# A change to a kernel

A Trainium2 kernel in Tile. Each change is traced through the code before it is run; then its result is given, and at the end why.

## The inputs

From the reference program:

~~~python
D_MODEL = 1024
BATCH = 1
SEQ = 1024
DEPTH = 2
CTX_LEN = 256
GRID_W = 64
D_MIX = D_MODEL
D_SSD = D_MIX // 2
SSD_HEAD_DIM = 64
SSD_HEADS = D_SSD // SSD_HEAD_DIM
SSD_GROUPS = 2
SSD_HPG = SSD_HEADS // SSD_GROUPS
SSD_STATE = 128
SSD_CONV = 3
SSD_CHUNK = 128
D_S5 = D_MIX - D_SSD
S5_CH = 16
S5_GROUPS = D_S5 // S5_CH
S5_STATE = 64
FFN_CONV = 3
D_FF = 2816
XBC_DIM = D_SSD + 2 * SSD_GROUPS * SSD_STATE
D_PROJ = D_SSD + XBC_DIM + 2 * SSD_HEADS + D_S5
NORM_EPS = 1e-6
kernel_name = 'hybrid_bidir_ssd_s5_flow_block'
~~~

The reference program's inputs, by name, type and shape:

~~~text
x: float32 [1, 1024, 1024]
c: float32 [1, 1024]
ctx: float32 [1, 256, 1024]
c_ctx: float32 [1024]
w_ada: float32 [2, 1024, 6144]
b_ada: float32 [2, 6144]
g_pre_mix: float32 [2, 1024]
g_post_mix: float32 [2, 1024]
g_pre_ffn: float32 [2, 1024]
g_post_ffn: float32 [2, 1024]
w_in: float32 [2, 1024, 2064]
ssd_conv_w: float32 [2, 3, 1024]
ssd_conv_b: float32 [2, 1024]
ssd_dt_bias: float32 [2, 2, 8]
ssd_a_log: float32 [2, 2, 8]
ssd_d: float32 [2, 8]
ssd_norm_g: float32 [2, 512]
s5_a_re: float32 [2, 2, 32, 64]
s5_a_im: float32 [2, 2, 32, 64]
s5_log_dt: float32 [2, 2, 32]
s5_b_re: float32 [2, 32, 64, 16]
s5_b_im: float32 [2, 32, 64, 16]
s5_c_re: float32 [2, 32, 16, 64]
s5_c_im: float32 [2, 32, 16, 64]
s5_d: float32 [2, 512]
s5_glu_w: float32 [2, 512, 512]
s5_glu_b: float32 [2, 512]
w_out: float32 [2, 1024, 1024]
ffn_w_up: float32 [2, 1024, 5632]
ffn_conv_w: float32 [2, 3, 5632]
ffn_conv_b: float32 [2, 5632]
ffn_w_down: float32 [2, 2816, 1024]
~~~

## The kernel

This version passes the check below. Parts that the changes do not touch are left out, as marked.

~~~python
import itertools
import math
from contextlib import ExitStack
import concourse.bass as bass
import concourse.tile as tile
from concourse import mybir
from concourse._compat import with_exitstack
F32 = mybir.dt.float32
F32R = mybir.dt.float32r
I32 = mybir.dt.int32
AF = mybir.ActivationFunctionType
OP = mybir.AluOpType
AX = mybir.AxisListType
P = 128
D = 1024
KT = D // P
SEQ = 1024
CTX = 256
TOK = SEQ + CTX
DEPTH = 2
# ... lines 21 to 27 left out
CA = TOK // 8 + GAP
# ... lines 29 to 34 left out
def dap(t, offset, dims):
    return bass.AP(tensor=t.tensor, offset=t.offset + offset, ap=[list(d) for d in dims])
class Queue:
    def __init__(self, kern, eng):
        self.kern, self.eng, self.last = kern, eng, None
    def __getattr__(self, name):
        f = getattr(self.eng, name)
        def call(*a, **k):
            i = f(*a, **k)
            if self.last is not None:
                self.kern.order(i, self.last)
            self.tail = i
            return i
        return call
class Ahead:
    def __init__(self, todo):
        self.todo, self.ready = list(todo), []
    def fetch(self):
        if self.todo:
            self.ready.append(self.todo.pop(0)())
    def __call__(self, fetch=True):
        if not self.ready:
            self.fetch()
        w = self.ready.pop(0)
# ... lines 59 to 64 stand in the diff
        self.dff = I["ffn_w_down"].shape[1]
        self.pe, self.sp = Queue(self, tc.nc.tensor), Queue(self, tc.nc.sync)
        self.bg, self.fg, self.late, self.flags, self.fgn, self.ytb = [], [], [], set(), 1, 2
        self.hold = None
        self.pause = False
    def pools(self):
        tc, ctx = self.tc, self.ctx
        self.const = ctx.enter_context(tc.tile_pool(name="const", bufs=1))
        self.par = ctx.enter_context(tc.tile_pool(name="par", bufs=2))
        self.tiny = ctx.enter_context(tc.tile_pool(name="tiny", bufs=1))
        self.wp = ctx.enter_context(tc.tile_pool(name="wp", bufs=2))
        self.act = ctx.enter_context(tc.tile_pool(name="act", bufs=1))
        self.units, self.unit_of = list(range(33)), {}
        self.psm = ctx.enter_context(tc.tile_pool(name="psm", bufs=4, space=bass.MemoryType.PSUM))
        self.pss = ctx.enter_context(tc.tile_pool(name="pss", bufs=4, space=bass.MemoryType.PSUM))
        self.dram = ctx.enter_context(tc.tile_pool(name="dram", bufs=1, space=bass.MemoryType.DRAM))
    def pool(self, name, bufs=1, **kw):
        return self.tc.tile_pool(name=name, bufs=bufs, reuse_waits="tile", **kw)
    def tick(self, n=1):
        for _ in range(n):
            late, self.late = self.late, []
            for k, f in late:
                if k:
                    self.late.append((k - 1, f))
                else:
                    f()
            for _ in range(self.fgn):
                while self.fg and next(self.fg[0], StopIteration) is StopIteration:
                    self.fg.pop(0)
            while self.bg and not self.pause:
                it = self.bg.pop(0)
                if next(it, StopIteration) is not StopIteration:
                    self.bg.append(it)
                    break
    def defer(self, k, f):
        self.late.append((k, f))
    def flush(self):
        while self.late:
            k, f = self.late.pop(0)
# ... lines 104 to 108 left out
    def flag(self, name, it):
        self.flags.add(name)
        def run():
            yield from it
# ... lines 113 to 115 left out
        return self.pss.tile([P, 512], F32, name=name, tag="ps")
# ... lines 117 to 133 left out
    def vexp(self, out, x, shape, pool=None):
# ... lines 135 to 150 left out
        s1, s2 = mk("ve_s1", I32), mk("ve_s2", I32)
# ... lines 152 to 154 left out
        v.tensor_scalar(s1, h, 127.0, 8388608.0, op0=OP.add, op1=OP.mult)
        v.tensor_scalar(s2, k, 127.0, 8388608.0, op0=OP.add, op1=OP.mult)
        v.scalar_tensor_tensor(q, q, 1.0, s1.bitcast(F32), op0=OP.add, op1=OP.mult)
        v.tensor_tensor(out, q, s2.bitcast(F32), op=OP.mult)
# ... lines 159 to 196 left out
    def s5_tables(self, l, pool, pa):
        nc, I = self.nc, self.I
        v = nc.vector
        lam = self.par.tile([P, 2, 3, 32], F32, name="lam", bufs=1)
        pw = pool.tile([P, 2, 9, 32], F32, name="pw")
# ... lines 202 to 204 left out
        if True:
            if True:
# ... lines 207 to 217 left out
                step = pa.tile([32, 2], F32, name="step")
# ... lines 219 to 262 left out
                fr = pa.tile([P, 2, 32], F32, name="fr")
# ... lines 264 to 284 left out
        T = dict(lam=lam, wt=self.dram.tile([P, GP, 2, 2, P], F32, name=f"wt{l}"),
# ... lines 286 to 293 left out
    def s5_tabw(self, l, T, par, pool, engs, G=2, nb=2, lag=0):
        nc = self.nc
        pw, nC, bb, dcol = par
        def put(w, e, d):
            for i in range(0, G, 2):
                ps = self.psum()
                for g in range(2):
                    for j in range(2):
                        self.pe.transpose(ps[:, (2 * g + j) * P:(2 * g + j + 1) * P],
                                          w[j][:, i + g].rearrange("p k c -> p (k c)"), self.ident)
                ws = pool.tile([P, 2, 2 * P], F32, name="ws", bufs=3 if lag else 1)
                nc.scalar.copy(ws.rearrange("p g n -> p (g n)"), ps)
                g0 = G * e + i
                self.defer(1, lambda ws=ws, g0=g0: self.sp.dma_start(
                    T["wt"][:, g0:g0 + 2, d].rearrange("p g j n -> p g (j n)"), ws))
# ... lines 309 to 319 left out
    def s5_tabc(self, l, T, par, pool, engs, G=2, nb=2, lag=0):
        nc, v = self.nc, self.nc.vector
        pw, nC, bb, dcol = par
# ... lines 323 to 336 left out
        def put(cc, bd, q, d, e):
            if e == 0:
                st["pk"] = self.psum()
            pk = st["pk"]
            k0 = 1 if d else 0
            for g in range(G):
                i = G * e + g
                for j in range(2):
                    self.pe.matmul(pk[32 * i:32 * i + 32, :P], bd[:, d, j, i].rearrange("p a c -> p (a c)"),
                                   cc[j][:, g, k0:k0 + 8].rearrange("p k c -> p (k c)"),
                                   start=j == 0, stop=j == 1, tile_position=(0, 32 * i))
            if e < 4 // G - 1:
                return
            pkv = pk[:, :P].rearrange("p (k c) -> p k c", c=CH)
            if d == 0:
                kks = st["kks"] = pool.tile([P, 15, CH], F32, name="kks")
                v.tensor_copy(kks[:, 7:15], pkv)
                v.scalar_tensor_tensor(kks[:, 7], self.eye16, dcol[:, q:q + 1], kks[:, 7], op0=OP.mult, op1=OP.add)
            else:
                kks = st["kks"]
                v.tensor_copy(kks[:, 0:7], pkv[:, 0:7])
                v.tensor_tensor(kks[:, 7], pkv[:, 7], kks[:, 7], op=OP.add)
                self.defer(1, lambda: self.sp.dma_start(dap(kk, q * P * 240, [[240, P], [1, 240]]),
                                                        kks.rearrange("p k c -> p (k c)")))
# ... lines 361 to 378 left out
        for _ in range(4 + 4 * lag):
# ... lines 380 to 383 left out
    def s5_inputs(self, T, X, ut, pool):
        nc = self.nc
        nxt = None
        for i in range(9):
            cur, nxt = nxt, []
            if i < 8:
# ... lines 390 to 392 left out
                for g in (2 * i, 2 * i + 1):
                    W = pool.tile([P, 2, 2, P], F32, name="tabW", bufs=3)
# ... lines 395 to 421 left out
        t = pool.tile([P, 2, 4, n], F32, name="sp")
# ... lines 423 to 455 left out
    def s5_save(self, X, xh, d):
        tail = self.sp.tail
# ... lines 458 to 462 left out
    def s5_out(self, T, ut, xh, yd, pool, c0=0):
# ... lines 464 to 466 left out
        for q in range(GP + 2):
            if q < GP:
# ... lines 469 to 475 left out
                H = self.unit(4 * CA).rearrange("p (h d c) -> p h d c", h=2, d=2)
# ... lines 477 to 483 left out
            if q % 4 == 0:
                Y = pool.tile([P, 8, CA], F32, name="Y8")
            r = 2 * (q % 2)
            ps = self.psm.tile([P, 512], F32, name="mm")
# ... lines 488 to 501 left out
    def params(self, l, q):
        nc, I, par = self.nc, self.I, self.par
        v = nc.vector
        pr = self.prs[l] = {}
# ... lines 506 to 515 left out
        ps = self.psum()
# ... lines 517 to 521 left out
        nt = 2 * self.dff // P
        n = 2 * nt
        fc = par.tile([P, 4 * nt], F32, name="fcols")
        fr = [par.tile([P, P], F32, name="frows", tag="rows", bufs=3) for _ in range(2)]
# ... lines 526 to 551 left out
        ps = self.psum()
# ... lines 553 to 557 left out
    def ada(self, l, pr, blocks, n1, ahead, gap=0):
# ... lines 559 to 562 left out
        nb = len(blocks)
        todo = [(i, k) for i in range(nb) for k in range(0, KT, n1)]
        raws, ps = {}, None
        for n in range(len(todo) + ahead):
            if n < len(todo):
                i, k = todo[n]
                if n1 == 1:
                    raw = self.unit(512).unsqueeze(1)
                else:
                    raw = self.wp.tile([P, n1, 512], F32, name="adaw", bufs=1)
# ... lines 573 to 575 left out
            if n >= ahead:
                i, k0 = todo[n - ahead]
                raw = raws.pop(n - ahead)
# ... lines 579 to 591 left out
        ps = self.psum()
# ... lines 593 to 598 left out
    def modvec(self, pr, which, k0=0, k1=KT):
# ... lines 600 to 614 left out
    def split(self, src, nk, n=P, eng=None):
        nc = self.nc
        raw = self.wp.tile([P, KT * P], F32, name="raw")
        hi = self.wp.tile([P, KT * P], F32R, name="whi")
        lo = self.wp.tile([P, KT * P], F32R, name="wlo")
        m = nk * n
        self.sp.last = nc.sync.dma_start(raw[:, :m].rearrange("p (k n) -> p k n", n=n), src)
# ... lines 622 to 625 left out
    def mm3(self, ps, w, a, sl, first=True, last=True):
        mm = self.nc.tensor.matmul
        whi, wlo = w
        for k, (ahi, alo) in enumerate(a):
            mm(ps, whi[:, k], ahi[:, sl], start=first and k == 0, stop=False)
            mm(ps, whi[:, k], alo[:, sl], start=False, stop=False)
            i = mm(ps, wlo[:, k], ahi[:, sl], start=False, stop=last and k == len(a) - 1)
        self.pe.last = i
    def unit(self, n, dt=F32):
        i = self.units.pop(0)
        u = self.act.tile([P, UN], F32, name="unit", tag=f"unit{i}")[:, :n]
        self.unit_of[u.tensor.name] = i
        return u if dt is F32 else u.bitcast(dt)
    def free(self, *ts):
        for t in ts:
            u = self.unit_of.pop(t.tensor.name, None)
            if u is not None:
                self.units.append(u)
    def stats(self, xs, n, pool, bufs=3):
        nc, v = self.nc, self.nc.vector
        tmp = lambda name: pool.tile([P, n], F32, name=name, tag="nt", bufs=bufs)
        acc = tmp("sq")
        nc.scalar.activation(acc, xs[0], AF.Square)
        for x in xs[1:]:
            sq = tmp("sqk")
            nc.scalar.activation(sq, x, AF.Square)
            v.tensor_tensor(acc, acc, sq, op=OP.add)
        nt = n // P
        yield
        ps = self.psum()
        for j in range(nt):
            self.pe.matmul(ps[:, j:j + 1], acc[:, j * P:(j + 1) * P], self.ones[:, 0:1], start=True, stop=True)
        rs = self.tiny.tile([P, 5], F32, name="rs")
        self.rstd(rs[:, :nt], ps[:, :nt], nt, len(xs) * P)
        R = acc
        yield
        for j0 in range(0, nt, 4):
            m = min(4, nt - j0)
# ... lines 664 to 667 left out
            nc.scalar.copy(R[:, j0 * P:(j0 + m) * P], ps[:, :m * P])
        return R
    def segs(self, t0, n):
        c = max(0, min(CTX - t0, n))
        return [(slice(a, b), r) for a, b, r in ((0, c, 1), (c, n, 0)) if a < b]
    def prenorm(self, xs, blk, R, A, B, out, pool, eng=None):
        for k in range(KT):
            out.append(self.split_act(self.normed(xs, k, blk, R, A, B, pool), blk[1], eng))
            yield
    def normed(self, xs, k, blk, R, A, B, pool):
        t0, n, _ = blk
        t = pool.tile([P, n], F32, name="pn_t", tag="nt")
        self.nc.vector.tensor_tensor(t, xs[k], R, op=OP.mult)
        for sl, r in self.segs(t0, n):
            self.nc.scalar.activation(t[:, sl], t[:, sl], AF.Identity, bias=B[:, k, r:r + 1], scale=A[:, k, r:r + 1])
        self.free(xs[k])
        return t
    def halves(self, src, n, out, pool):
        h = n // 2
        v, g = self.nc.vector, self.nc.gpsimd
        lo, hi = slice(0, h), slice(h, n)
        out += [[] for _ in range(7)]
        for k in range(KT // 2):
            b1, b2 = src(k), src(k + 4)
            t12, t34 = self.unit(n), self.unit(n)
            t1, t2, t3, t4 = t12[:, lo], t12[:, hi], t34[:, lo], t34[:, hi]
            g.tensor_tensor(t1, b1[:, hi], b1[:, lo], op=OP.subtract)
            v.tensor_tensor(t3, b2[:, hi], b1[:, hi], op=OP.subtract)
            g.tensor_tensor(t2, b2[:, hi], t1, op=OP.subtract)
            v.tensor_tensor(t4, b2[:, lo], t2, op=OP.subtract)
            for i, t in enumerate((b1[:, lo], t2, t3, t4, t1, b2[:, lo], b2[:, hi])):
                u = self.unit(n, F32R)
                self.nc.scalar.copy(u[:, lo], t)
                (g if i % 2 else v).tensor_tensor(u[:, hi], t, u[:, lo].bitcast(F32), op=OP.subtract)
# ... lines 702 to 735 stand in the diff
        def mul(i):
            ps = self.psm.tile([P, 512], F32, name="mm")[:, :n // 2]
            self.mm3(ps, w[i], b[i], slice(0, n // 2))
# ... lines 739 to 752 stand in the diff
        (eng or self.nc.vector).tensor_tensor(lo, t, hi.bitcast(F32), op=OP.subtract)
        return hi, lo
    def postnorm(self, xs, blk, G, pool, save):
        nc, v = self.nc, self.nc.vector
        t0, n, _ = blk
        R = yield from self.stats(xs, n, pool, self.nb)
        for k in range(KT):
            xk = pool.tile([P, n], F32, name="xk", tag="nt")
            self.sp.dma_start(xk, self.xd[:, k, t0:t0 + n])
            v.tensor_tensor(xs[k], xs[k], R, op=OP.mult)
            for sl, r in self.segs(t0, n):
                v.scalar_tensor_tensor(xs[k][:, sl], xs[k][:, sl], G[:, k, r:r + 1], xk[:, sl], op0=OP.mult, op1=OP.add)
            if save:
                self.sp.dma_start(self.xd[:, k, t0:t0 + n], xs[k])
            yield
    def load_block(self, blk, pool, copy):
        t0, n, _ = blk
        xt = pool.tile([P, KT, HB], F32, name="xt", tag="big", bufs=2)
        T = []
        for j in range(n // P):
            tok = t0 + j * P
            for h in range(2):
                t = self.unit(512)
                src = dap(self.I["ctx"], tok * D + 512 * h, [[D, P], [1, 512]]) if tok < CTX else \
                    dap(self.I["x"], (tok - CTX) * D + 512 * h, [[D, P], [1, 512]])
                self.sp.dma_start(t, src)
                T.append(t)
        yield
        for i, t in enumerate(T):
# ... lines 782 to 785 left out
            self.free(t)
            copy(xt[:, 4 * h:4 * h + 4, j * P:(j + 1) * P], ps.rearrange("p (k t) -> p k t", k=4))
            if h:
                yield
        return [xt[:, k] for k in range(KT)]
    def save_block(self, xs, blk):
        t0, n, _ = blk
        for k in range(KT):
            self.sp.dma_start(self.xd[:, k, t0:t0 + n], xs[k])
    def store_out(self, xs, blk, pool):
        nc = self.nc
        t0, n, _ = blk
        for j in range(n // P):
            for h in range(2):
# ... lines 800 to 802 left out
                ob = pool.tile([P, 512], F32, name="ob", tag="nt")
                nc.scalar.copy(ob, ps)
                self.sp.dma_start(dap(self.out, (t0 - CTX + j * P) * D + h * 512, [[D, P], [1, 512]]), ob)
# ... lines 806 to 810 left out
            ps = self.psm.tile([P, 512], F32, name="mm")[:, :n]
# ... lines 812 to 814 left out
    def proj_first(self, ws, a):
        o = [[(t0, n, self.psm.tile([P, 512], F32, name="mm")[:, :n]) for t0, n in BLK0[0][2]] for _ in ws]
# ... lines 817 to 821 left out
        def it(pieces):
# ... lines 823 to 826 left out
    def proj_u(self, w, H, m, blocks, ut, pool):
# ... lines 828 to 835 left out
        def put():
            for g in range(8):
                self.sp.dma_start(dap(ut, (8 * m + g) * CA, [[NG * CA, CH], [CH * NG * CA, T8], [1, CA]]),
                                  ub[g * CH:(g + 1) * CH])
        self.defer(0, put)
    def split_dt(self, l):
        nc, g = self.nc, self.nc.gpsimd
        raw = self.wp.tile([P, KT, 16], F32, name="rawdt", tag="raw")
        self.sp.last = nc.sync.dma_start(raw, self.win(l, 1536, 16))
# ... lines 845 to 854 left out
        for _, t0, n, ps in self.proj(w, H, parts):
# ... lines 856 to 859 left out
        for _, t0, n, ps in self.proj(w, H, parts):
# ... lines 861 to 890 left out
    def proj_conv(self, W, H, i, parts, xbc, pr, halo, pool, pp, src=None):
# ... lines 892 to 918 left out
    def ssd_pre(self, dtT, pr, cumr, keep, pool, S):
        nc, v = self.nc, self.nc.vector
        W = NCH * 16
# ... lines 922 to 949 left out
        self.after = v.scalar_tensor_tensor(v3(dA), v3(dt), -1.0, pr["ea"][:, None, :].to_broadcast([P, NCH, 16]),
                               op0=OP.mult, op1=OP.mult)
        yield
        ps = self.psum()
# ... lines 954 to 961 left out
        ps = self.psum()
# ... lines 963 to 973 left out
        ps = self.psum()
        self.pe.transpose(ps[:, :P], cum[:, :P], self.ident)
        self.pe.transpose(ps[:W - P, P:2 * P], cum[:, P:], self.ident)
        cr = pool.tile([P, 2 * P], F32, name="cr")
# ... lines 978 to 990 left out
        ps = self.psum()
# ... lines 992 to 1042 left out
    def ssd_loads(self, c, dr, xbc, out, pool):
# ... lines 1044 to 1047 left out
        if out:
            C["R"] = []
            for d in range(2):
                R = pool.tile([P, 8, P], F32, name="R", bufs=5)
# ... lines 1052 to 1057 left out
    def ssd_first(self, C, hf, S, xbc, dr, pool):
# ... lines 1059 to 1074 left out
        for d, hp in ((0, C["hf"]), (1, C["hb"])):
            R = C["R"][d]
# ... lines 1077 to 1093 left out
    def ssd_second(self, C, pr, yp, pool):
# ... lines 1095 to 1102 left out
        Y = pool.tile([P, 4, P], F32, name="Y", tag="yt", bufs=self.ytb)
        nc.gpsimd.tensor_tensor(Y, C["xf"], pr["dcol"].unsqueeze(2).to_broadcast([P, 4, P]), op=OP.mult)
        v.tensor_tensor(Y, v4(yd), Y, op=OP.add)
        off = [(hp, ec) for hp, ec in zip((C["hf"], C["hb"]), C["ec"]) if hp is not None]
        for hp, ec in off:
# ... lines 1108 to 1112 left out
            v.tensor_tensor(yp if hp is off[-1][0] else Y, Y, ec, op=OP.add)
    def ssd_norm(self, yp, tok, xbc, Y, blks, pr, pool):
# ... lines 1115 to 1119 left out
        R = yield from self.stats([yp[:, k] for k in range(4)], 2 * P, pool, 2)
        for b, (t0, n, _) in enumerate(blks):
            a, e = max(tok, t0), min(tok + 2 * P, t0 + n)
            if a >= e:
                continue
            sl = slice(a - tok, e - tok)
            for k in range(4):
                if Y[b][k] is None:
                    Y[b][k] = self.unit(n)
                v.scalar_tensor_tensor(Y[b][k][:, a - t0:e - t0], yp[:, k, sl], pr["ssd_norm_g"][:, k:k + 1], R[:, sl],
                                       op0=OP.mult, op1=OP.mult)
    def gate_load(self, yd, k, t0, segs):
        g = self.unit(sum(n for _, n in segs))
        for o, n in segs:
            c0 = (t0 + o) // T8 + (GAP if t0 + o >= CTX else 0)
            self.sp.dma_start(g[:, o:o + n].rearrange("p (t c) -> p t c", t=T8),
                              yd[k * P:(k + 1) * P, :, c0:c0 + n // T8])
        return g
    def gate_gelu(self, g):
        self.nc.scalar.activation(g, g, AF.Gelu_apprx_tanh)
    def s5_gate(self, W, G, GS, segs, pieces, Y, pr):
        nc, v = self.nc, self.nc.vector
        for m in range(4):
            w = W()
            s = self.unit(sum(n for _, n in segs))
            for o, n in pieces:
                ps = self.psm.tile([P, 512], F32, name="mm")[:, :n]
                self.mm3(ps, w, GS, slice(o, o + n))
                nc.scalar.activation(s[:, o:o + n], ps, AF.Tanh, bias=pr["hglu_b"][:, m:m + 1], scale=0.5)
                v.scalar_tensor_tensor(s[:, o:o + n], s[:, o:o + n], 1.0, G[m][:, o:o + n], op0=OP.add, op1=OP.mult)
            Y[4 + m] = self.unit(sum(n for _, n in segs))
            for o, n in segs:
                nc.scalar.activation(Y[4 + m][:, o:o + n].rearrange("p (c t) -> p c t", t=T8),
                                     s[:, o:o + n].rearrange("p (t c) -> p c t", t=T8), AF.Copy, scale=0.5)
            self.free(s, G[m])
            yield
        self.free(*itertools.chain(*GS))
    def wout(self, W, blk, y, new, mt, pool=None):
        nc = self.nc
        a = []
        for k in range(KT):
            a.append(self.split_act(y[k], blk[1], pool=pool))
            self.free(y[k])
        for m in range(KT):
            w = W()
            out = new()
            mt.append(out)
            for o, n in blk[2]:
                ps = self.psm.tile([P, 512], F32, name="mm")[:, :n]
                self.mm3(ps, w, a, slice(o, o + n))
# ... lines 1170 to 1176 stand in the diff
        F = 2 * self.dff
        f = pr["ffn"]
        gsz = -(-nt // ng)
        groups, j = [], 0
        for i in range(ng):
            e = j + (nt - j) // (ng - i)
            groups.append(list(range(j, e)))
            j = e
        def up_tile(j):
            half = []
            for s in range(2):
                ft = s * nt + j
                w = self.split(dap(self.I["ffn_w_up"], l * D * F + ft * P, [[F, P], [P * F, KT], [1, P]]), KT, eng=nc.gpsimd if s or l else None)
                c = pool.tile([P, n], F32, name="fc", bufs=self.fcb)
                for o, m in pieces:
                    row = CTX if t0 + o < CTX else 64
                    ps = self.psm.tile([P, 512], F32, name="mm")[:, :m]
                    self.mm3(ps, w, h2, slice(o, o + m))
                    cp = c[:, o:o + m]
                    nc.scalar.activation(cp, ps, AF.Identity, bias=f[3][:, ft:ft + 1], scale=f[1][:, ft:ft + 1])
                    cr = cp.rearrange("p (r w) -> p r w", w=row)
                    pv = ps.rearrange("p (r w) -> p r w", w=row)
                    v.scalar_tensor_tensor(cr[:, :, 1:], pv[:, :, :row - 1], f[0][:, ft:ft + 1], cr[:, :, 1:],
                                           op0=OP.mult, op1=OP.add)
                    v.scalar_tensor_tensor(cr[:, :, :row - 1], pv[:, :, 1:], f[2][:, ft:ft + 1], cr[:, :, :row - 1],
                                           op0=OP.mult, op1=OP.add)
                half.append(c)
                self.tick()
            nc.scalar.activation(half[0], half[0], AF.Silu)
            v.tensor_tensor(half[0], half[0], half[1], op=OP.mult)
            g = pool.tile([P, 2, n], F32R, name="g", bufs=gsz + 1)
# ... lines 1208 to 1239 stand in the diff
                if j not in G:
                    G[j] = up_tile(j)
# ... lines 1242 to 1252 stand in the diff
                    acc.append(new())
                self.tick()
                for o, c in pieces:
                    ps = self.psm.tile([P, 512], F32, name="mm")[:, :c]
                    self.mm3(ps, w, [G[j] for j in grp], slice(o, o + c))
                    if gi == 0:
# ... lines 1259 to 1264 stand in the diff
    def mods(self, l, cbs, which, par=False, gap=0):
        if par:
            yield from self.params(l, self.sp)
        yield from self.ada(l, self.prs[l], cbs, 2, 1, gap)
        for w in which:
            self.modvec(self.prs[l], w)
    def chain(self, l, blk, mt, out, pool, hd=None):
        pr = self.prs[l]
        A, B = pr["A2"], pr["ada"][:, 24:32]
        yield from self.postnorm(mt, blk, pr["G1"], pool, True)
        R = yield from self.stats(mt, blk[1], pool, self.nb)
        if hd is not None:
            for k in range(KT):
                self.sp.dma_start(hd[k], self.normed(mt, k, blk, R, A, B, pool))
                yield
        elif l == DEPTH - 1:
            yield from self.halves(lambda k: self.normed(mt, k, blk, R, A, B, pool), blk[1], out, pool)
        else:
            yield from self.prenorm(mt, blk, R, A, B, out, pool)
    def s5_setup(self, l, side, engs):
        pt = self.stack.enter_context(self.pool(f"tp{l}", side=side))
        with self.pool(f"s5a{l}", side=side) as pa:
            tp = yield from self.s5_tables(l, pt, pa)
        with self.pool(f"tab{l}", side=side) as pb:
            yield from self.s5_tabw(l, self.T[l], tp, pb, engs)
            for _ in range(4):
                yield
            yield from self.s5_tabc(l, self.T[l], tp, pb, engs)
    def open_keep(self, l):
        es = ExitStack()
        return es, es.enter_context(self.pool(f"keep{l}", side="right"))
    def layer(self, l, H):
        nc, dr = self.nc, self.dram
        pr = self.prs[l]
        last = l == DEPTH - 1
        g = nc.gpsimd
        blks = BLK1 if last else BLK0
# ... lines 1302 to 1308 left out
        pz = [(0, CTX, HB - CTX)] + p1 if last else p0 + p1
        halo = self.par.tile([P, 8, 2], F32, name="halo")
        lefts, es = ExitStack(), ExitStack()
        rights, keep = self.open_keep(l) if l else self.keep0
        S = {}
        tile_ = lambda c: lambda: self.split(self.win(l, c * P), KT, eng=g)
        W = Ahead([tile_(4 + i) for i in range(0 if l else 3, 4)] +
                  [lambda m=m: self.split(self.win(l, 1552 + m * P), KT, eng=g) for m in range(4)] +
# ... lines 1317 to 1320 left out
        with self.inp0 if l == 0 else ExitStack() as es0:
# ... lines 1322 to 1331 left out
            T = self.T[l]
# ... lines 1333 to 1357 left out
        X = px.tile([P, 2, 32, CA + 1], F32, name="X")
        with self.pool(f"inb{l}", side="right") as pool:
            conv = lambda i, p, pp=None: self.proj_conv(W, H, i, p, xbc, pr, halo, pool, pp)
            with self.pool(f"si{l}") as pu:
                it = self.s5_inputs(T, X, ut, pu)
# ... lines 1363 to 1380 left out
            post = lefts.enter_context(self.pool(f"sp{l}"))
# ... lines 1382 to 1413 left out
        Y, mt = [[None] * KT for _ in range(2)], []
# ... lines 1415 to 1419 left out
        def work():
# ... lines 1421 to 1430 left out
            G, GS = [[], []], [[], []]
# ... lines 1432 to 1450 left out
            for k in range(4):
                G[1].append(self.gate_load(yd, k, blks[1][0], segs[1]))
# ... lines 1453 to 1455 left out
            gate = self.s5_gate(W, G[0], GS[0], segs[0], blks[0][2], Y[0], pr)
            for k in range(4):
                self.gate_gelu(G[1][k])
            for k in range(4):
                next(gate)
                GS[1].append(self.split_act(G[1][k], tot))
                yield
            next(gate, None)
            yield from self.s5_gate(W, G[1], GS[1], segs[1], blks[1][2], Y[1], pr)
        bg = work()
        def fill(it, n):
            for _ in range(n):
                next(it, None)
        pl = pool
        pool = rights.enter_context(self.pool(f"ssd{l}", side="right"))
        self.ytb = 3
        hf, norms = None, []
        for t in range(NCH + 2):
            if t + 1 < NCH and t + 1 not in C:
                C[t + 1] = self.ssd_loads(t + 1, ds, xbc, t + 1 >= first, pl)
            if t < NCH:
                cur = self.ssd_first(C[t], hf, S, xbc, ds, pool)
                hf = next(cur)
            old = list(norms)
            for i in old:
                next(i, None)
            c = t - 1
            if first <= c < NCH:
                if c % 2 == 0:
                    yp = pool.tile([P, 4, 2 * P], F32, name="yp", bufs=2)
                self.ssd_second(C[c], pr, yp[:, :, (c % 2) * P:(c % 2 + 1) * P], pool)
                if c % 2:
                    norms.append(self.ssd_norm(yp, (c - 1) * P, xbc, Y, blks, pr, pool))
                    next(norms[-1])
            fill(cur, 1)
            if t == 8:
                bg = itertools.chain(bg, self.wout(W, blks[0], Y[0], lambda: self.unit(blks[0][1]), mt))
            n = (4,4,5,5,5,5,5,3,2,2,2,2)[t]
            fill(bg, n // 2)
            for i in old:
                next(i, None)
            fill(bg, n - n // 2)
            if t > 6:
                self.tick(1)
        for i in norms:
            fill(i, 5)
        fill(bg, 100)
        rights.close()
        while self.bg:
            self.tick()
        self.nb = 4 if last else 3
        pn = es.enter_context(self.pool(f"n{l}", self.nb))
        pm = es.enter_context(self.pool(f"m{l}", 8))
        new = lambda: pm.tile([P, blks[0][1]], F32, name="acc")
        mt1, H2 = [], [[], []]
        with self.pool(f"wa{l}") if last else ExitStack() as pw:
            it = self.wout(W, blks[1], Y[1], new, mt1, pw if last else None)
            ch = self.chain(l, blks[0], mt, H2[0], pn)
            for _ in range(7):
                fill(it, 1)
                fill(ch, 3)
            for i in (it, ch):
                fill(i, 100)
        self.before = es
        self.stack = fs = ExitStack()
        pg = fs.enter_context(self.pool(f"f{l}", 2))
        self.fgn = 2
        hd = [self.dram.tile([P, blks[1][1]], F32, name=f"h{k}") for k in range(KT)] if last else None
        self.fg = [self.chain(l, blks[1], mt1, H2[1], pn, hd)]
        if not last:
# ... lines 1526 to 1531 stand in the diff
            return t
        H = [[], []]
        def finish(b, acc):
            blk = blks[b]
            yield from self.postnorm(acc, blk, pr["G2"], pn, not last)
            if last:
                yield from self.store_out(acc, blk, pn)
            else:
# ... lines 1540 to 1547 stand in the diff
                if b == 0:
                    self.bg.append(self.mods(1, range(4, 12), ("G1", "A2", "G2")))
            self.fg.append(finish(b, acc))
        while self.bg or last and self.fg:
            self.tick()
        self.flush()
        fs.close()
        return H
    def run(self):
        nc, tc = self.nc, self.tc
        self.pools()
        self.consts()
        self.xd = self.dram.tile([P, KT, TOK], F32, name="xd")
        self.prs = [None] * 2
        self.T = [None] * 2
        H = [[], []]
        v, g = nc.vector, nc.gpsimd
        self.keep0 = self.open_keep(0)
        self.tabs = ExitStack()
        pt = self.tabs.enter_context(self.pool("tp0", side="right"))
        def run(it):
            try:
                while True:
                    next(it)
            except StopIteration as e:
                return e.value
        self.inp0 = ExitStack()
        self.pin = self.inp0.enter_context(self.pool("in0", side="right"))
        with self.pool("r0", side="right") as pool, self.pool("nr0", 3, side="right") as p2, self.pool("s5a0") as pa:
# ... lines 1577 to 1579 left out
            next(par)
            ld = self.load_block(BLK0[0], pool, nc.scalar.copy)
            next(ld)
            ada = [self.ada(0, pr[0], range(h, 4, 2), 1, 16) for h in range(2)]
            ws = []
            for i in range(2):
                for _ in range(8):
                    next(ada[0])
                ws.append(self.split(self.win(0, (4 + i) * P), KT, eng=g))
            xt = run(ld)
            for _ in range(16):
                next(ada[1])
            st = self.stats(xt, HB, p2)
            for _ in range(11):
                next(ada[0])
            next(st)
            next(st)
            tb = self.s5_tables(0, pt, pa)
            next(tb)
            ld1 = self.load_block(BLK0[1], pool, v.tensor_copy)
            next(ld1)
# ... lines 1601 to 1603 left out
            R = run(st)
            run(ada[0])
            self.modvec(pr[0], "A1", 0, 4)
            pn = self.prenorm(xt, BLK0[0], R, pr[0]["A1"], pr[0]["ada"], H[0], p2, g)
# ... lines 1608 to 1626 left out
            R = run(st)
# ... lines 1628 to 1641 left out
        for l in range(DEPTH):
            H = self.layer(l, H)
# ... lines 1644 to 1652 left out
def kernel(**inputs):
# ... lines 1654 to 1665 left out
    for i, (shape, dtype) in enumerate(_OUTS):
        dt = _mybir.dt.from_np(_np.dtype(dtype))
        outs.append(nc.dram_tensor(f"out_{i}_dram", shape, dt, kind="ExternalOutput").ap())
# ... lines 1669 to 1672 left out
~~~

## The check

Each version is built for the chip and then run in the instruction-level simulator with its race detector on. The run must end, and the outputs must be finite and agree with the reference within bounds. A version can fail by a data race, a semaphore race, a deadlock, NaN or inf, wrong values, a read of memory that it has not written, or a refusal by the build. The simulator fills memory that was never written with NaN and refuses most reads of bytes that still belong to an earlier tile. Tile gives a tile its slot at its first write; tiles of one tag take their slots in the order in which the code first writes them, while other ready work may be reordered; a deadlock over slots is found when the kernel is built. The race detector takes semaphore waits and drains, with what follows from them, as order. Queue order serves between TensorE's matmuls and transposes, except in the row-tile case below; on another engine it does not order a compute instruction's write after an earlier compute instruction's read, whatever the distance. It also counts as data races, when nothing orders them, two engines on one PSUM bank and 32-partition quadrant, reads included; two matmuls from different row tiles of one tiling mode into one bank and quadrant; and two Pool instructions in which different Q7 cores both read or both write the same 16 partitions, the cores being counted from each operand's start partition. A wait on an engine's compute instruction covers its earlier compute instructions. Most reads of SBUF or PSUM bytes last written under another tensor's name are refused, padding included.

## Change 1, to the kernel above

~~~diff
--- before.py
+++ after.py
@@ -59,6 +59,42 @@
         if fetch:
             self.fetch()
         return w
+class Steps:
+    def __init__(self, todo):
+        self.todo, self.out, self.gen = list(todo), None, None
+    def begin(self):
+        self.out, self.gen = [], iter(())
+        if self.todo:
+            self.gen = self.todo.pop(0)(self.out)
+            next(self.gen)
+    def step(self):
+        next(self.gen, None)
+    def take(self):
+        if self.out is None:
+            self.begin()
+        for _ in self.gen:
+            pass
+        out = self.out
+        self.begin()
+        return out
+class Steps:
+    def __init__(self, todo):
+        self.todo, self.out, self.gen = list(todo), None, None
+    def begin(self):
+        self.out, self.gen = [], iter(())
+        if self.todo:
+            self.gen = self.todo.pop(0)(self.out)
+            next(self.gen)
+    def step(self):
+        next(self.gen, None)
+    def take(self):
+        if self.out is None:
+            self.begin()
+        for _ in self.gen:
+            pass
+        out = self.out
+        self.begin()
+        return out
 class Kern:
     def __init__(self, ctx, tc, I, out):
         self.ctx, self.tc, self.nc, self.I, self.out = ctx, tc, tc.nc, I, out
@@ -702,34 +738,51 @@
                 out[i].append((u[:, lo], u[:, hi]))
             self.free(t12, t34)
             yield
-    def left(self, src, pool):
+    def slot(self, pool):
+        i, self.ring = self.ring, (self.ring + 1) % 9
+        if i < 4:
+            return self.wp.tile([P, 2, 4 * P], F32R, name="ws", tag=("whi", "wlo")[i % 2])
+        return pool.tile([P, 2, 4 * P], F32R, name="ws", bufs=5)
+    def raw(self, pool):
+        i, self.raws = self.raws, (self.raws + 1) % 4
+        if i < 2:
+            return self.wp.tile([P, KT * P], F32, name="raw")
+        return pool.tile([P, KT * P], F32, name="rw", bufs=2)
+    def slot_split(self, x, pool, eng):
+        m = x.shape[-1]
+        w = self.slot(pool)
+        self.nc.scalar.copy(w[:, 0, :m], x)
+        eng.tensor_tensor(w[:, 1, :m], x, w[:, 0, :m].bitcast(F32), op=OP.subtract)
+        f = lambda t: t.rearrange("p (k n) -> p k n", n=P)
+        return f(w[:, 0, :m]), f(w[:, 1, :m])
+    def left(self, src, out, pool):
         nc, v, g = self.nc, self.nc.vector, self.nc.gpsimd
         m = 4 * P
-        raw = [self.wp.tile([P, KT * P], F32, name="raw"), pool.tile([P, KT * P], F32, name="raw2", bufs=1)]
+        raw = [self.raw(pool) for _ in range(2)]
         for s in range(2):
             self.sp.last = nc.sync.dma_start(raw[s].rearrange("p (k n) -> p k n", n=P), src(s))
         a11, a12, a21, a22 = [raw[s][:, j * m:(j + 1) * m] for s in range(2) for j in range(2)]
         s1, s2, s3, s4 = [self.unit(m) for _ in range(4)]
-        f = lambda t: t.rearrange("p (k n) -> p k n", n=P)
-        def put(x, eng):
-            w = pool.tile([P, 2, m], F32R, name="sw", bufs=5)
-            nc.scalar.copy(w[:, 0], x)
-            eng.tensor_tensor(w[:, 1], x, w[:, 0].bitcast(F32), op=OP.subtract)
-            return f(w[:, 0]), f(w[:, 1])
+        put = lambda x, eng: out.append(self.slot_split(x, pool, eng))
+        yield
         g.tensor_tensor(s1, a21, a22, op=OP.add)
+        put(a11, v)
+        yield
         g.tensor_tensor(s2, s1, a11, op=OP.subtract)
-        hi, lo = self.wp.tile([P, KT * P], F32R, name="whi"), self.wp.tile([P, KT * P], F32R, name="wlo")
-        nc.scalar.copy(hi, raw[0])
-        v.tensor_tensor(lo[:, :m], a11, hi[:, :m].bitcast(F32), op=OP.subtract)
-        w = [(f(hi[:, :m]), f(lo[:, :m])), put(s2, v)]
+        put(s2, v)
+        yield
         g.tensor_tensor(s3, a11, a21, op=OP.subtract)
-        w += [put(s3, v), put(a22, g), put(s1, v)]
-        g.tensor_tensor(lo[:, m:], a12, hi[:, m:].bitcast(F32), op=OP.subtract)
-        w.append((f(hi[:, m:]), f(lo[:, m:])))
+        put(s3, v)
+        yield
+        put(a22, g)
+        yield
+        put(s1, v)
+        yield
         g.tensor_tensor(s4, a12, s2, op=OP.subtract)
-        w.append(put(s4, g))
+        put(a12, g)
+        yield
+        put(s4, g)
         self.free(s1, s2, s3, s4)
-        return w
     def seven(self, w, b, n, ra, rb):
         v = self.nc.vector
         lo, hi = slice(0, n // 2), slice(n // 2, n)
@@ -739,14 +792,21 @@
             return ps
         add = lambda o, ps, x: v.tensor_tensor(o, ps, x, op=OP.add)
         self.nc.scalar.copy(ra[:, lo], mul(0))
+        yield
         add(ra[:, hi], mul(1), ra[:, lo])
+        yield
         add(rb[:, hi], mul(2), ra[:, hi])
+        yield
         add(rb[:, lo], mul(3), rb[:, hi])
+        yield
         ps = mul(4)
         add(rb[:, hi], ps, rb[:, hi])
         add(ra[:, hi], ps, ra[:, hi])
+        yield
         add(ra[:, lo], mul(5), ra[:, lo])
+        yield
         add(ra[:, hi], mul(6), ra[:, hi])
+        yield
     def split_act(self, t, n, eng=None, pool=None):
         hi, lo = [pool.tile([P, n], F32R, name="sa", bufs=2 * KT) if pool else self.unit(n, F32R) for _ in range(2)]
         self.nc.scalar.copy(hi, t)
@@ -1170,7 +1230,7 @@
                 nc.scalar.copy(out[:, o:o + n], ps)
             yield
         self.free(*itertools.chain(*a))
-    def ffn(self, l, blk, h2, new, pr, pool, ng, tail=iter(())):
+    def ffn(self, l, blk, h2, new, pr, pool, ng):
         nc, v = self.nc, self.nc.vector
         t0, n, pieces = blk
         nt = self.dff // P
@@ -1208,32 +1268,6 @@
             nc.scalar.copy(g[:, 0], half[0])
             v.tensor_tensor(g[:, 1], half[0], g[:, 0].bitcast(F32), op=OP.subtract)
             return g[:, 0], g[:, 1]
-        def up_pair(j):
-            F0 = l * D * F + j * P
-            w = self.left(lambda s: dap(self.I["ffn_w_up"], F0 + s * nt * P, [[F, P], [P * F, KT], [1, P]]), pool)
-            r = [pool.tile([P, n], F32, name=f"fr{s}", bufs=1) for s in range(2)]
-            self.seven(w, h2, n, *r)
-            self.tick()
-            half = []
-            for s in range(2):
-                ft = s * nt + j
-                c = pool.tile([P, n], F32, name="fc", bufs=self.fcb)
-                nc.scalar.activation(c, r[s], AF.Identity, bias=f[3][:, ft:ft + 1], scale=f[1][:, ft:ft + 1])
-                cr, rr = c.rearrange("p (r w) -> p r w", w=64), r[s].rearrange("p (r w) -> p r w", w=64)
-                v.scalar_tensor_tensor(cr[:, :, 1:], rr[:, :, :63], f[0][:, ft:ft + 1], cr[:, :, 1:],
-                                       op0=OP.mult, op1=OP.add)
-                v.scalar_tensor_tensor(cr[:, :, :63], rr[:, :, 1:], f[2][:, ft:ft + 1], cr[:, :, :63],
-                                       op0=OP.mult, op1=OP.add)
-                half.append(c)
-            self.tick()
-            nc.scalar.activation(half[0], half[0], AF.Silu)
-            v.tensor_tensor(half[0], half[0], half[1], op=OP.mult)
-            g = pool.tile([P, 2, n], F32R, name="g", bufs=gsz + 1)
-            nc.scalar.copy(g[:, 0], half[0])
-            v.tensor_tensor(g[:, 1], half[0], g[:, 0].bitcast(F32), op=OP.subtract)
-            return g[:, 0], g[:, 1]
-        if len(h2) == 7:
-            up_tile = up_pair
         G, acc = {}, []
         for gi, grp in enumerate(groups):
             for j in grp:
@@ -1242,11 +1276,7 @@
             if gi + 1 < ng:
                 j = groups[gi + 1][0]
                 G[j] = up_tile(j)
-            if gi + 1 == ng:
-                self.free(*itertools.chain(*itertools.chain(*h2) if len(h2) == 7 else h2))
             for m in range(KT):
-                if gi + 1 == ng:
-                    next(tail, None)
                 w = self.split(dap(self.I["ffn_w_down"], (l * self.dff + grp[0] * P) * D + m * P,
                                    [[D, P], [P * D, len(grp)], [1, P]]), len(grp), eng=nc.gpsimd)
                 if gi == 0:
@@ -1259,6 +1289,82 @@
                         nc.scalar.copy(acc[m][:, o:o + c], ps)
                     else:
                         v.tensor_tensor(acc[m][:, o:o + c], ps, acc[m][:, o:o + c], op=OP.add)
+        self.free(*itertools.chain(*h2))
+        return acc
+    def ffn_halves(self, l, blk, B, W, new, pr, pool, ng, tail):
+        nc, v = self.nc, self.nc.vector
+        t0, n, _ = blk
+        nt = self.dff // P
+        f = pr["ffn"]
+        gsz = -(-nt // ng)
+        cuts = [nt * i // ng for i in range(ng + 1)]
+        groups = [list(range(*c)) for c in zip(cuts, cuts[1:])]
+        post = iter(())
+        def gate(j, r, out):
+            half = []
+            for s in range(2):
+                ft = s * nt + j
+                c = pool.tile([P, n], F32, name="fc", bufs=2)
+                nc.scalar.activation(c, r[s], AF.Identity, bias=f[3][:, ft:ft + 1], scale=f[1][:, ft:ft + 1])
+                half.append(c)
+            yield
+            for s in range(2):
+                ft = s * nt + j
+                cr, rr = half[s].rearrange("p (r w) -> p r w", w=64), r[s].rearrange("p (r w) -> p r w", w=64)
+                v.scalar_tensor_tensor(cr[:, :, 1:], rr[:, :, :63], f[0][:, ft:ft + 1], cr[:, :, 1:],
+                                       op0=OP.mult, op1=OP.add)
+                v.scalar_tensor_tensor(cr[:, :, :63], rr[:, :, 1:], f[2][:, ft:ft + 1], cr[:, :, :63],
+                                       op0=OP.mult, op1=OP.add)
+                if s == 0:
+                    nc.scalar.activation(half[0], half[0], AF.Silu)
+                yield
+            v.tensor_tensor(half[0], half[0], half[1], op=OP.mult)
+            yield
+            g = pool.tile([P, 2, n], F32R, name="g", bufs=gsz + 1)
+            nc.scalar.copy(g[:, 0], half[0])
+            yield
+            v.tensor_tensor(g[:, 1], half[0], g[:, 0].bitcast(F32), op=OP.subtract)
+            out += [g[:, 0], g[:, 1]]
+        def up(j):
+            nonlocal post
+            w = W.take()
+            r = [pool.tile([P, n], F32, name=f"fr{s}", bufs=2) for s in range(2)]
+            for i, _ in enumerate(self.seven(w, B, n, *r)):
+                W.step()
+                next(post, None)
+                if i in (2, 5):
+                    self.tick()
+            for _ in post:
+                pass
+            G[j] = []
+            post = gate(j, r, G[j])
+        G, acc = {}, []
+        for gi, grp in enumerate(groups):
+            for j in grp + groups[gi + 1][:1] if gi + 1 < ng else grp:
+                if j not in G:
+                    up(j)
+            if gi + 1 == ng:
+                self.free(*itertools.chain(*itertools.chain(*B)))
+                for _ in post:
+                    pass
+            for m in range(KT):
+                if gi + 1 == ng:
+                    next(tail, None)
+                raw = self.raw(pool)[:, :len(grp) * P]
+                self.sp.last = nc.sync.dma_start(raw.rearrange("p (k n) -> p k n", n=P),
+                                                 dap(self.I["ffn_w_down"], (l * self.dff + grp[0] * P) * D + m * P,
+                                                     [[D, P], [P * D, len(grp)], [1, P]]))
+                w = self.slot_split(raw, pool, nc.gpsimd)
+                next(post, None)
+                if gi == 0:
+                    acc.append(new())
+                self.tick()
+                ps = self.psm.tile([P, 512], F32, name="mm")[:, :n]
+                self.mm3(ps, w, [G[j] for j in grp], slice(0, n))
+                if gi == 0:
+                    nc.scalar.copy(acc[m], ps)
+                else:
+                    v.tensor_tensor(acc[m], ps, acc[m], op=OP.add)
         for _ in tail:
             pass
         return acc
@@ -1526,6 +1632,11 @@
             self.bg += [self.flag("A1", self.mods(1, range(4), ("A1",), True)),
                         self.s5_setup(1, "right", itertools.repeat(g))]
         self.fcb = 3
+        nt, F = self.dff // P, 2 * self.dff
+        self.ring = self.raws = 0
+        up = lambda j: lambda out: self.left(lambda s: dap(self.I["ffn_w_up"], l * D * F + (s * nt + j) * P,
+                                                           [[F, P], [P * F, KT], [1, P]]), out, pg)
+        LW = Steps([up(j) for j in range(nt)] * 2)
         def load(k):
             t = pn.tile([P, blks[1][1]], F32, name="hk", tag="nt")
             self.sp.dma_start(t, hd[k])
@@ -1540,8 +1651,10 @@
                 R = yield from self.stats(acc, blk[1], pn)
                 yield from self.prenorm(acc, blk, R, self.prs[1]["A1"], self.prs[1]["ada"], H[b], pn)
         for b, blk in enumerate(blks):
-            tail = self.halves(load, blk[1], H2[1], pn) if last and b == 0 else iter(())
-            acc = self.ffn(l, blk, H2[b], new, pr, pg, 5, tail)
+            if last:
+                acc = self.ffn_halves(l, blk, H2[b], LW, new, pr, pg, 6, iter(()) if b else self.halves(load, blk[1], H2[1], pn))
+            else:
+                acc = self.ffn(l, blk, H2[b], new, pr, pg, 5)
             if not last:
                 while "A1" in self.flags:
                     self.tick()
~~~

### Trace

1. Hunks in order.
 - `class Steps` is added twice; it touches no device memory.
 - `slot` deals out a ring of 9: indices 0–3 go to `wp` tags `whi`/`wlo`, indices 4–8 to `ws` in the FFN pool (`bufs=5`).
 - `raw` deals out a ring of 4: two `wp` `raw`, two `rw`.
 - `left` becomes a generator filling `out`, one split part per step.
 - `seven` yields after each product.
 - `ffn` loses `up_pair` and `tail`.
 - `ffn_halves` is new: `gate`, `up`, down loop with `slot_split`, `fr` bufs 2, `fc` bufs 2, 6 groups.
 - `layer` sets `ring`, `raws` and builds `LW` with 2·nt entries; the last layer calls `ffn_halves`.

2. Duplicate class: the second definition replaces an identical first one. Harmless.

3. Do the parts still arrive in the order that `seven` expects? The old list was a11, s2, s3, a22, s1, a12, s4. The new `put` calls are a11, s2, s3, a22, s1, a12, s4. `seven` calls `mul(0)` to `mul(6)` over `w[i]`, so the mapping stands. Each sum is formed before its use: s1 before s2 (`s1, a11`), and s4 after s2.

4. Does the number of steps match? `begin` advances to the first `yield`, after the two DMAs. Six more yields follow, then `put(s4, g)` and `self.free(...)` with no yield, so seven calls of `step` finish it. `seven` yields seven times, and `up` calls `W.step()` on each. One `up` therefore makes the whole next weight set, 7 tiles, and the four s units are freed by its end.

5. Do the tiles fit during a run of `up` calls? The first `take` fills puts 0–6 (ring 0–6). In the first `up`, after `mul(0)` comes put 7 (ring 7), after `mul(1)` put 8 (ring 8), after `mul(2)` put 9 (ring 0), whose old tile `mul(0)` has already read. After `mul(6)` comes put 13 at ring 4, old tile read by `mul(4)`. Each reuse waits only for earlier code. Within consecutive `up` calls nine slots suffice, so that is sound.

6. The down loop also calls `self.slot_split(raw, pool, nc.gpsimd)`, thus `slot`. What is live then? dff is 2816, so nt = 22, and `cuts` for ng = 6 is 0, 3, 7, 11, 14, 18, 22. Group 0 runs `up` on `grp + groups[1][:1]` = 0, 1, 2, 3. The puts so far are 7 from the first `take` plus 4·7 = 35, so `self.ring` = 35 mod 9 = 8.

7. The set made during `up(3)` is puts 28–34, ring indices 1, 2, 3, 4, 5, 6, 7. Nothing has read it: its readers are the products of `up(4)`, which the code reaches in group 1, after the eight down products of group 0. Live by tag: `whi` one (ring 2), `wlo` two (rings 1 and 3), `ws` four (4, 5, 6, 7). Capacities: `wp` has `bufs=2`, so `whi` 2 and `wlo` 2; `ws` 5.

8. Down trips of group 0:
 - m = 0: ring 8, tag `ws`, the fifth slot. It is available once put 26, the previous ring 8, has been read by `mul(5)` of `up(3)`.
 - m = 1: ring 0, tag `whi`. Put 27 was there, read by `mul(6)` of `up(3)`. Available.
 - m = 2: ring 1, `("whi", "wlo")[1 % 2]` = `wlo`. Both `wlo` slots hold puts 28 and 30, i.e. a11 and s3 of the set for j = 4. Put 28 is released only after `mul(0)` of `up(4)`.

9. Could the scheduler run `mul(0)` of `up(4)` ahead of down m = 2, so that the slot comes free? Its inputs are ready (`B` and put 28), and `mm3` uses the raw `self.nc.tensor.matmul`, which the `Queue` order does not chain. However, `mul` writes `self.psm.tile([P, 512], F32, name="mm")`, the same tag as the down product's `ps`. Tiles of one tag are first written in code order, and the `mm` tile of down m = 2 precedes that of `up(4)`. Its first write is the matmul reading the `wlo` tile that has no slot. So: down m = 2 weights wait for `mul(0)` of `up(4)`; that waits for the `mm` tile of down m = 2; that waits for the weights. The cycle is closed.

10. Might a different slot choice escape it? Free slots help only inside a tag. A spare `whi` or `ws` slot cannot serve the `wlo` request, since `tag=("whi", "wlo")[i % 2]` fixes it. Earlier `wlo` users through `split` do not add room. With 7 of 9 tiles held for the next `up`, only two others exist, while eight down trips walk the ring in fixed steps. The block has no branch skipping this, so the cycle arises on every schedule.

11. Raw ring: each `left` takes two and each down trip one. After `up(3)`, `begin` has been called five times, so raws stand at 10 mod 4 = 2. The set for j = 4 was fully split in `up(3)`, so its raws are finished with and the down trips only wait on older readers. This closes.

12. Units: a half set `B` holds 7·4 = 28, and `left` takes 4, giving 32 of 33. `tail` starts after `self.free` of `B` and after the pending `left` has finished and freed its four; `halves` then needs 28 plus 2. No exhaustion shows here.

13. `post`: `gate` fills `G[j]` by `out +=`; `up` drains it before replacing it, and the down loop calls `next(post, None)` before `mm3`. In group 0 `post` belongs to j = 3, outside `grp`. In the last group it is drained first. `G[j]` is complete before each read. `g` needs 4 plus 1 with `gsz` = 4 and `bufs` 5.

14. Operands: `slot_split` reads and writes SBUF on ScalarE, VectorE and GpSimd; no Pool operand is in PSUM. Space: taking n = 512, `rw` adds 4 KiB over `raw2` and `fr` adds 4 KiB, while `fc` gives back 2 KiB and `g` 4 KiB. Growth is about 2 KiB, and the total cannot be formed from the printed lines.

15. Weighing: order of parts, step count, raws, units and gating all close. The slot cycle at m = 2 of group 0 in the last layer is certain and is found while the schedule is made, before any simulated value. The forecast is a deadlock over the `wlo` slots, caught by the build.

Verdict before the run: it deadlocks (chance of passing: 4 in 100).

### Result

The version deadlocked.

~~~text
DeadlockException: Deadlock detected!
Tile ws_24547 (needed by I-24548, InstTensorCopy from kernel.py::754) is waiting for a slot of tag 'wlo' of pool 'wp' (bufs=2); all of that tag's slots are held by ws_24344, ws_24387.
Tile raw_24636 (needed by I-24637, InstDMACopy from kernel.py::1354) is waiting for a slot of tag 'raw' (without tag= or offset=, a tile's tag is its name) of pool 'wp' (bufs=2); all of that tag's slots are held by raw_24545, raw_24619.
Tile ws_24621 (needed by I-24622, InstTensorCopy from kernel.py::754) is waiting for a slot of tag 'ws' (without tag= or offset=, a tile's tag is its name) of pool 'f1' (bufs=5); all of that tag's slots are held by ws_24420, ws_24439, ws_24459, ws_24485, ws_24603.
Tile rw_24654 (needed by I-24656, InstDMACopy from kernel.py::763) is waiting for a slot of tag 'rw' (without tag= or offset=, a tile's tag is its name) of pool 'f1' (bufs=2); all of that tag's slots are held by rw_24582, rw_24653.
If the tiles on a line above must be live at the same time, raise bufs= for their tag or give some of them another tag.
  line 1782, in kernel: with _tile.TileContext(nc) as tc:
~~~

## Trying a fix

Steps 7 to 9 found this fault. In the message's first line `ws_24547` is the down weight of m = 2, and holders `ws_24344` and `ws_24387` are puts 28 and 30. A repair must make the next set only once the down trips have nearly ended.

~~~diff
--- before.py
+++ after.py
@@ -88,5 +88,5 @@
     def step(self):
         next(self.gen, None)
-    def take(self):
+    def take(self, ahead=True):
         if self.out is None:
             self.begin()
@@ -94,5 +94,8 @@
             pass
         out = self.out
-        self.begin()
+        if ahead:
+            self.begin()
+        else:
+            self.out, self.gen = None, iter(())
         return out
 class Kern:
@@ -1326,7 +1329,7 @@
             v.tensor_tensor(g[:, 1], half[0], g[:, 0].bitcast(F32), op=OP.subtract)
             out += [g[:, 0], g[:, 1]]
-        def up(j):
+        def up(j, ahead):
             nonlocal post
-            w = W.take()
+            w = W.take(ahead)
             r = [pool.tile([P, n], F32, name=f"fr{s}", bufs=2) for s in range(2)]
             for i, _ in enumerate(self.seven(w, B, n, *r)):
@@ -1341,7 +1344,8 @@
         G, acc = {}, []
         for gi, grp in enumerate(groups):
-            for j in grp + groups[gi + 1][:1] if gi + 1 < ng else grp:
+            js = grp + groups[gi + 1][:1] if gi + 1 < ng else grp
+            for j in js:
                 if j not in G:
-                    up(j)
+                    up(j, j != js[-1])
             if gi + 1 == ng:
                 self.free(*itertools.chain(*itertools.chain(*B)))
@@ -1351,4 +1355,6 @@
                 if gi + 1 == ng:
                     next(tail, None)
+                if m == KT - 2:
+                    W.begin()
                 raw = self.raw(pool)[:, :len(grp) * P]
                 self.sp.last = nc.sync.dma_start(raw.rearrange("p (k n) -> p k n", n=P),
@@ -1356,4 +1362,7 @@
                                                      [[D, P], [P * D, len(grp)], [1, P]]))
                 w = self.slot_split(raw, pool, nc.gpsimd)
+                if m >= KT - 2:
+                    for _ in range(3):
+                        W.step()
                 next(post, None)
                 if gi == 0:
~~~

No next set is live for m = 0 to 5. From m = 6 its seven parts and one down weight span eight of nine slots, and its two raws plus two down raws fill the raw ring of four exactly. In the last group, the second half set's 28 units plus four make 32 of 33. A fault hidden behind the deadlock is the main remaining risk. Chance of passing: 83 in 100.

The patched version passed the check.

The run confirms that the build now orders the whole program and that its values pass; it was not run on a chip. The patch cures the fault, giving up the next set's overlap with the last `up` before each down loop. "A repair must make the next set only once the down trips have nearly ended" is too strong: separate tags for the down weights would also break the cycle. The patch edits the second `class Steps`, which is the one in force; the first still lacks `ahead` and is the redundant copy.

## Why change 1 failed

The rule that decides the case is the stated one that tiles of one tag are first written in code order: a slot request may wait only for readers that do not themselves come behind it through another tag, here `mm`. Before the change, `left` was called inside `up_pair` just before `seven`, so no set outlived an `up` into the down loop.

On a chip. The build stops while the instructions are being ordered, so no program exists and nothing reaches a chip.

The trace in hindsight. The forecast was right, and by the real cause. Steps 6 to 9 decided it, and their arithmetic holds.

Step 9's link through `mm` rests on the code-order rule; the message does not print it. Step 11's rings do fill in the message, but as a consequence of the stalled down trips. Step 12's unit count held while the code was traced: the error is raised at the `with _tile.TileContext(nc)` line, whose exit does the scheduling, and an empty `self.units` would have failed earlier at `pop(0)`.

The failing build stopped before any simulated value could be tested. The patched version leaves the `post` code and the tile sizes as they were and passes, which bears both out for that version. Step 14's total still rests on left-out lines.

To carry over. When a change prefetches a set of tiles across another loop that draws from the same ring, count by tag what the set holds when that loop starts, and check whether any request in that loop waits on a consumer that cannot run until the request is served, as here, where the consumer's `mm` tile comes later in code order.
